# A change to a kernel

A Trainium2 kernel in raw Bass. Each change is traced through the code before it is run; then its result is given, and at the end why.

## The inputs

From the reference program:

~~~python
D_MODEL = 1024
BATCH = 1
SEQ = 512
DEPTH = 1
N_HEADS = 8
HEAD_DIM = 64
ATTN_WIDTH = N_HEADS * HEAD_DIM
KV_RANK = 128
IDX_HEADS = 8
IDX_DIM = 64
TOPK_MAX = 256
Q_BLOCK = 128
CHUNK = 128
GMLP_GROUPS = 4
GMLP_GROUP_DIM = 128
GMLP_WIDTH = GMLP_GROUPS * GMLP_GROUP_DIM
NUM_BUCKETS = 32
MAX_DISTANCE = 128
N_GROUPS = 4
EXPERTS_PER_GROUP = 8
N_EXPERTS = N_GROUPS * EXPERTS_PER_GROUP
TOP_K_INNER = 2
D_FF_EXPERT = 256
EPS = 1e-6
IN_SIZES = (ATTN_WIDTH, KV_RANK, IDX_HEADS * IDX_DIM, IDX_DIM, IDX_HEADS, GMLP_WIDTH, GMLP_WIDTH, D_MODEL, D_MODEL)
IN_COLS = ATTN_WIDTH + KV_RANK + IDX_HEADS * IDX_DIM + IDX_DIM + IDX_HEADS + 2 * GMLP_WIDTH + 2 * D_MODEL
DEPTH_2 = 2
N_HEADS_2 = 16
ATTN_WIDTH_2 = N_HEADS_2 * HEAD_DIM
DILATED_PATTERNS = ((128, 1), (512, 4), (2048, 16))
N_GROUPS_2 = len(DILATED_PATTERNS)
FOX_Q_BLOCK = 128
ROT_DIM = HEAD_DIM // 4
ROPE_THETA = 500000.0
D_FF = -(-8 * D_MODEL // (3 * 256)) * 256
RMS_EPS = 1e-6
NEG_INF = -1e30
def setup_inputs(seed=0):
    out = dict(first_inputs(seed))
    for name, value in second_inputs(seed + 1).items():
        if name != "x":
            out[name + "_2"] = value
    return out
def setup_inputs(seed=0):
    import zlib
    import numpy as np
    out = dict(_drawn_inputs(seed))
    spreads = {}
    factors = {'kv_norm_g': 4.367,
     'ln_v_g': 8.0,
     'ln_v_b': 5.228,
     'b_spatial': 8.0,
     'norm1_g': 3.17,
     'router_expert_b': 2.69,
     'final_norm_g': 4.301,
     'a_norm_2': 8.0,
     'b_norm_2': 6.675,
     'final_norm_2': 7.146,
     'ffn_norm_2': 5.805}
    for name, (base, spread) in spreads.items():
        noise = np.random.default_rng([zlib.crc32(name.encode()), seed]).standard_normal(out[name].shape)
        drawn = base * np.exp(spread * noise) if base else spread * noise
        out[name] = __import__('jax').numpy.asarray(drawn.astype(out[name].dtype))
    for name, factor in factors.items():
        out[name] = (out[name] * factor).astype(out[name].dtype)
    return out
~~~

## The kernel

This version passes the check below. Parts that the changes do not touch are left out, as marked.

~~~python
import concourse.bass as bass
from concourse import mybir
from contextlib import ExitStack
F32 = mybir.dt.float32
F32R = mybir.dt.float32r
I32 = mybir.dt.int32
ALU = mybir.AluOpType
ACT = mybir.ActivationFunctionType
AXX = mybir.AxisListType.X
P = 128
T = 512
NT = T // P
D = 1024
KD = D // P
HALF = 512
HH = 8
# ... lines 17 to 28 left out
BAND = T + P
# ... lines 30 to 33 left out
C_IDENT = 0
# ... lines 35 to 45 left out
C_COLS = C_SIN + 128
B_MISC, B_Q, B_QI, B_V, B_U, B_GATES = 0, 1, 3, 5, 7, 9
B_PROJ = 17
B_WOUT = 21
B_DIL = 25
B_AOUT = 61
B_FFN = [65, 115]
B_FOX = 99
# ... lines 54 to 56 left out
FF_CHUNK = [0, 8, 16]
FF_BLOCK = [0, 12, 24]
NORM_IN, NORM_MOE, NORM_A, NORM_F0, NORM_B, NORM_F1 = range(6)
def two_blocks_kernel(nc, a):
    ctx = ExitStack()
    def at(name, kb, shape, dt=F32):
        return nc.alloc_sbuf_tensor_at(name, shape, dt, offset=int((kb + 16) * 1024))
    X = at("X", 1, [P, NT, D])
    cst = at("cst", 17, [P, C_COLS])
# ... lines 66 to 100 left out
    w_low = at("w_low", 61, [P, 2, 2048], F32R)
    h_high = at("h_high", 77, [P, KD, T], F32R)
# ... lines 103 to 109 stand in the diff
    bs_b = at("bs_b", AR + 61, [P, 4, P])
    uT = at("uT", AR + 16, [P, 4, T])
# ... lines 112 to 122 left out
    relb_wide = at("relb_wide", AR + 54.25, [32, HH, P])
    onehot = at("onehot", AR + 58.5, [32, BAND])
# ... lines 125 to 142 left out
    both = at("both", AR + 13, [P, NT, NE])
# ... lines 144 to 183 left out
    ncb = at("ncb", AR + 24, [P, HH, T])
    o_high, o_low = h_high, h_low
# ... lines 186 to 192 left out
    fz = at("fz", AR + 93.75, [P, NT, 16])
    fm = at("fm", AR + 94, [P, NT, 16])
# ... lines 195 to 201 stand in the diff
    d_list = nc.dram_tensor("d_list", [SLOTS * R, 1], I32, kind="Internal").ap()
    d_o = nc.dram_tensor("d_o", [3, T, D], F32, kind="Internal").ap()
    d_lse = nc.dram_tensor("d_lse", [3, T, 16], F32, kind="Internal").ap()
    bank = [ctx.enter_context(nc.psum_tensor(f"bank{i}", [P, 512], F32)) for i in range(8)]
    G = bank[0:4]
    TB = bank[4:6]
    SB = bank[6:8]
    S3 = [bank[6], bank[7], bank[2]]
    T3 = [bank[4], bank[5], bank[3]]
    ident = cst[:, C_IDENT:C_IDENT + P]
    ones = cst[:, C_ONES:C_ONES + P]
# ... lines 213 to 220 left out
    band_vec_loaded = sem("band_vec_loaded")
# ... lines 222 to 224 left out
    low_done = sem("low_done")
# ... lines 226 to 235 left out
    turn_free = sem("turn_free")
    relb_wide_done = sem("relb_wide_done")
    band_psum = sem("band_psum")
    band_copied = sem("band_copied")
    band_stored = sem("band_stored")
    toep_loaded = sem("toep_loaded")
    in_out = sem("in_out")
    misc_copied = sem("misc_copied")
    in_evac = sem("in_evac")
# ... lines 245 to 248 left out
    ix_scores = sem("ix_scores")
# ... lines 250 to 282 left out
    rt_out = sem("rt_out")
# ... lines 284 to 316 left out
    dl_out = sem("dl_out")
# ... lines 318 to 332 left out
    ff_out = sem("ff_out")
    ff_silu = sem("ff_silu")
    ff_mul = sem("ff_mul")
    ff_high = sem("ff_high")
    ff_low = sem("ff_low")
# ... lines 338 to 350 left out
    fo_nc = sem("fo_nc")
    fo_ncb = sem("fo_ncb")
    fo_out = sem("fo_out")
# ... lines 354 to 372 left out
    def tokens(t, chunk, tile, order):
        if order == 0:
            return t[:, chunk, tile * P:(tile + 1) * P]
        return t[:, chunk, tile:T:NT]
    @block.sync
    def _(sp):
        def load(n, slot, pieces):
            if not isinstance(n, int) or n >= 2:
                sp.wait_ge(low_done, n - 1)
# ... lines 382 to 396 left out
        sp.dma_start(cst[:, :], a["table"]).then_inc(cst_loaded, 16)
# ... lines 398 to 400 left out
        load_tall(B_Q, w_in, 0)
        for dst, src in ((onehot[:, :], a["buckets"]), (relb[:, :], a["rel_bias"])):
            sp.dma_start(dst, src).then_inc(band_vec_loaded, 16)
# ... lines 404 to 411 stand in the diff
        sp.dma_start(w_uv[:, :], a["w_uv"][0].rearrange("r h d -> r (h d)")).then_inc(uk_loaded, 16)
        for i in range(2):
# ... lines 414 to 419 stand in the diff
                     a["b_spatial"][0].rearrange("g i -> (g i)").partition_broadcast(P)).then_inc(bs_loaded, 16)
        sp.wait_ge(band_stored, 16)
        for h in range(HH):
            flat = d_band[h, P - 1:P - 1 + P * (BAND - 1)].rearrange("(p m) -> p m", m=BAND - 1)
# ... lines 424 to 439 left out
        for half in range(2):
# ... lines 441 to 450 left out
        for k in range(2):
            sp.dma_start(d_rows[k * T:(k + 1) * T, :].rearrange("(t p) d -> p t d", p=P),
                         xn[:, :, :]).then_inc(rows_stored, 16)
# ... lines 454 to 463 left out
        def up(j, b):
            w_g, w_u = expert("w_gate", j), expert("w_up", j)
            if not isinstance(j, int) or j >= 2:
                sp.wait_ge(m_gu, j - 1)
            for q in range(2):
                dst = m_w[:, b, q, :].rearrange("p (k n) -> p k n", k=4)
                sp.dma_start(dst[:, :, 0:FE], w_g[:, 4 * q:4 * q + 4, :]).then_inc(m_up[b][q], 16)
                sp.dma_start(dst[:, :, FE:2 * FE], w_u[:, 4 * q:4 * q + 4, :]).then_inc(m_up[b][q], 16)
# ... lines 472 to 516 left out
        def ffn_loads(l):
            w_gu, w_dn = by_k(a["ffn_w_gu_2"][l]), a["ffn_w_down_2"][l]
            for r, chunks in enumerate(FF_ROUNDS):
                n0 = B_FFN[l] + FF_BLOCK[r]
# ... lines 521 to 527 left out
                for half in range(2):
                    for i in range(2):
                        n = n0 + chunks + 2 * half + i
                        k0, kn = FF_CHUNK[r] + 4 * i, min(4, chunks - 4 * i)
# ... lines 532 to 544 left out
        for hf in range(2):
# ... lines 546 to 554 left out
        for t in range(NT):
            sp.wait_ge(nm_rows, 7 * NT + t + 1)
            sp.dma_start(a["out"][0, t * P:(t + 1) * P, :], xn[:, t, :]).then_inc(out_stored, 16)
        sp.wait_ge(out_stored, 16 * NT)
    @block.tensor
    def _(pe):
        def phase_mark():
            pe.drain().then_inc(phase_done, 1)
        def phase_end(k):
            phase_mark()
            pe.wait_ge(phase_done, 3 * k)
        def pass3(out, sta, mov, start, stop):
            pe.matmul(out, sta[0], mov[0], start=start, stop=False)
            pe.matmul(out, sta[0], mov[1], start=False, stop=False)
            return pe.matmul(out, sta[1], mov[0], start=False, stop=stop)
        def weights(slot, k):
            return shaped(w_high, slot, k), shaped(w_low, slot, k)
        def block_ready(n):
            pe.wait_ge(low_done, n + 1)
        chunk = [0]
        def turn(tiles):
            m = chunk[0]
            chunk[0] += 1
            if m >= 2:
                pe.wait_ge(turn_free, m - 1)
# ... lines 580 to 589 stand in the diff
            for t in range(NT):
                if start and free is not None:
                    free(t)
                for k in range(kn):
                    sta = (tokens(act[0], k0 + k, t, order), tokens(act[1], k0 + k, t, order))
                    last = pass3(outs[t][:, :], sta, (wh[:, k, :], wl[:, k, :]), start and k == 0, stop and k == kn - 1)
                if stop:
                    last.then_inc(done, 1)
# ... lines 598 to 625 stand in the diff
                    last = pass3(G[(j0 + m) % 4][:, :], (wh[:, k, c], wl[:, k, c]),
                                 (h_high[:, k, :], h_low[:, k, :]), k == 0, k == KD - 1)
                if m == 0:
                    last.then_inc(in_out, 1)
# ... lines 630 to 651 stand in the diff
                if unit >= 2:
                    pe.wait_ge(ix_relu, unit - 1)
                rows = slice(DH * (h % 2), DH * (h % 2) + DH)
                pe.matmul(SB[unit % 2][:, 0:(qt + 1) * P], qiT[rows, h // 2, qt * P:(qt + 1) * P],
                          kiT[rows, 0:(qt + 1) * P], start=True, stop=True).then_inc(ix_scores, 1)
                unit += 1
        for i in range(2):
            tall(B_U + i, 16 + 2 * i).then_inc(in_out, 1)
        with pe.Fori(0, 2) as it:
            for c in range(2):
                n = B_GATES + c
                pe.wait_ge(low_done, 2 * it + n + 1)
                wh, wl = weights(n % 2, 8)
                for m in range(2):
                    j = 20 + 2 * c + m
                    pe.wait_ge(in_evac, 4 * it + j - 7)
                    for k in range(KD):
                        cc = slice(m * P, (m + 1) * P)
                        last = pass3(G[j % 4][:, :], (wh[:, k, cc], wl[:, k, cc]),
                                     (h_high[:, k, :], h_low[:, k, :]), k == 0, k == KD - 1)
                    last.then_inc(in_out, 1)
# ... lines 673 to 734 left out
        pe.wait_ge(turn_free, chunk[0])
        def late_gate(i):
# ... lines 737 to 741 left out
            wh, wl = weights(n % 2, 8)
            cc = slice((i % 2) * P, (i % 2 + 1) * P)
# ... lines 744 to 746 left out
            last.then_inc(in_out, 1)
# ... lines 748 to 752 left out
        pe.wait_ge(turn_free, chunk[0])
        pe.wait_ge(g_done, 1)
        phase_end(2)
        for b in range(4):
            block_ready(B_PROJ + b)
            wh, wl = weights((B_PROJ + b) % 2, 4)
            src0 = 0 if b % 2 == 0 else 4
            for m in range(4):
                if b:
                    pe.wait_ge(pj_free, 4 * (b - 1) + m + 1)
                for k in range(4):
                    cc = slice(m * P, (m + 1) * P)
                    last = pass3(G[m][:, :], (wh[:, k, cc], wl[:, k, cc]),
                                 (h_high[:, src0 + k, :], h_low[:, src0 + k, :]), k == 0, k == 3)
                last.then_inc(pj_out, 1)
        phase_mark()
        def rows_out(n0, act, out, free, before=None):
            for half in range(2):
                for kh in range(2):
                    if before and half == 0:
                        before(kh)
                    def wait_free(t):
                        if half:
                            pe.wait_ge(free, t + 1)
                        elif before:
                            pe.wait_ge(pj_free, 13 + t)
# ... lines 779 to 792 stand in the diff
                pe.matmul(SB[0][:, t * NE:(t + 1) * NE], ones if q < t else cst[:, C_TRIS:C_TRIS + P],
                          both[:, q, :], start=(q == 0), stop=(q == t))
        for q in range(NT):
            last = pe.matmul(SB[1][:, 0:NE], ones, both[:, q, :], start=(q == 0), stop=(q == NT - 1))
# ... lines 797 to 809 left out
        def up(j, b, uses, before):
            pe.wait_ge(m_xt, j + 1)
            for q in range(2):
                if q and before is not None:
                    turn_he()
                pe.wait_ge(m_up[b][q], 32 * uses)
                w = m_w[:, b, q, :].rearrange("p (k n) -> p k n", k=4)
                for k in range(4):
                    if q == 0 and k == 3 and before is not None:
                        pe.wait_ge(m_he, before + 1)
                    last = pe.matmul(G[b][0:R, :], xt[:, b, 4 * q + k, :], w[:, k, :],
                                     start=(q + k == 0), stop=(q == 1 and k == 3))
            last.then_inc(m_gu, 1)
# ... lines 823 to 841 left out
        up(1, 1, 1, 0)
        down(0, 0, 1, lambda: rows_come(1, 2))
        with pe.Fori(1, n_trips) as i:
            turn_rows(2 * i + 1, 1)
            up(2 * i, 0, i + 1, 2 * i - 1)
            down(2 * i - 1, 1, i, lambda: rows_come(0, i + 2))
            turn_rows(2 * i + 2, 0)
            up(2 * i + 1, 1, i + 1, 2 * i)
            down(2 * i, 0, i + 1, lambda: rows_come(1, i + 2))
        pe.wait_ge(m_he, 2 * n_trips)
        pe.matmul(SB[1][0:R, 0:R], ident[:, 0:R], ident[:, 0:R], start=True, stop=True)
        turn_he()
        down(2 * n_trips - 1, 1, n_trips)
        for q in range(2):
            pe.wait_ge(m_up[0][q], 32 * n_trips + 32)
# ... lines 857 to 865 stand in the diff
            if m >= 2:
                pe.wait_ge(dl_evac, m - 1)
            for kh in range(2):
                if t == 0:
                    block_ready(n + kh)
                wh, wl = weights((n + kh) % 2, 4)
                for k in range(4):
                    sta = [tokens(x, 4 * kh + k, t, min(v % 3, 1)) for x in hh]
                    last = pass3(G[2 + m % 2][:, :], sta, (wh[:, k, :], wl[:, k, :]),
                                 kh + k == 0, kh == 1 and k == 3)
# ... lines 876 to 882 stand in the diff
            g = v % 3
            pe.wait_ge(dl_rot, v + 1)
            if v:
                pe.wait_ge(at_copied, unit0)
            for kind in range(2):
                for m in range(4):
                    turn([qk[:, 4 * kind + t, m * P:(m + 1) * P] for t in range(NT)])
            pe.wait_ge(turn_free, chunk[0])
# ... lines 891 to 951 left out
        for c in range(KD):
            turn([xn[:, t, c * P:(c + 1) * P] for t in range(NT)])
        pe.wait_ge(turn_free, chunk[0])
        rows_out(B_AOUT, hh, ao_out, ao_free)
        phase_end(10)
        def swiglu(l):
            for r, chunks in enumerate(FF_ROUNDS):
                n0 = B_FFN[l] + FF_BLOCK[r]
                f0 = 22 * l + FF_CHUNK[r]
# ... lines 961 to 971 stand in the diff
                            for k in range(KD):
                                last = pass3(G[2 * c + m][:, :], (wh[:, k, cc], wl[:, k, cc]),
# ... lines 974 to 995 stand in the diff
                last = pass3(SB[0][:, t * 16:(t + 1) * 16], (tokens(h_high, k, t, 0), tokens(h_low, k, t, 0)),
                             (fw_high[:, k, :], fw_low[:, k, :]), k == 0, k == KD - 1)
        last.then_inc(fo_logit, 1)
        pe.wait_ge(fo_f, 1)
        for t in range(NT):
            for q in range(t + 1):
                last = pe.matmul(SB[1][:, t * 16:(t + 1) * 16], ones if q < t else cst[:, C_TRI:C_TRI + P],
# ... lines 1003 to 1005 left out
        for t in range(NT):
            last = pe.transpose(SB[0][0:16, t * P:(t + 1) * P], c_tok[:, t, :], ident)
        last.then_inc(fo_sel, 1)
        def project_fox(hf, i):
# ... lines 1010 to 1014 left out
            if kind < 2:
                if m % 2 == 0:
                    block_ready(n + m // 2)
                wh, wl = weights((n + m // 2) % 2, 8)
                cc = slice((m % 2) * P, (m % 2 + 1) * P)
# ... lines 1020 to 1022 left out
            else:
                for kh in range(2):
                    if m == 0:
                        block_ready(n + kh)
                    wh, wl = weights((n + kh) % 2, 4)
                    for k in range(4):
                        last = pass3(out[:, :], [tokens(x, 4 * kh + k, m, 0) for x in hh],
                                     (wh[:, k, :], wl[:, k, :]), kh + k == 0, kh == 1 and k == 3)
                    if kh == 0 and m == NT - 1:
                        last.then_inc(block_used, 1)
            last.then_inc(fo_out, 1)
        def out_fox(i):
            b, t = divmod(i, NT)
            n, kh = B_BOUT + b, b // 2
            if t == 0:
                block_ready(n)
            if i >= 2:
                pe.wait_ge(bo_free, i - 1)
            wh, wl = weights(n % 2, 4)
            for k in range(4):
# ... lines 1043 to 1055 stand in the diff
                   out_fox if hf else lambda i: project_fox(1, i), FOX_UNITS[hf])
            pe.wait_ge(at_done, 28 + NT * (hf + 1))
            pe.wait_ge(at_copied, 96 + 32 * (hf + 1))
            for m in range(4):
                turn([fo_tok[:, t, m * P:(m + 1) * P] for t in range(NT)])
        pe.wait_ge(turn_free, chunk[0])
        phase_end(12)
# ... lines 1063 to 1070 stand in the diff
    def _(act):
        def phase_mark():
            act.drain().then_inc(phase_done, 1)
        def phase_end(k):
            phase_mark()
            act.wait_ge(phase_done, 3 * k)
# ... lines 1077 to 1086 left out
        def norm_tile(q, t, ready, count):
            act.wait_ge(ready, count)
            act.activation(xn[:, t, :], X[:, t, :], ACT.Square, accum_out=ss[:, t:t + 1]).then_inc(nm_squares, 1)
            act.wait_ge(nm_mean, q + 1)
            act.activation(rms[:, t:t + 1], msq[:, t:t + 1], ACT.Sqrt).then_inc(nm_root, 1)
        chunk = [0]
# ... lines 1093 to 1113 left out
        chunk[0] += 1
        for c in range(KD):
            turned_high(h_high[:, c, :], gcol[:, 0, c:c + 1])
        act.wait_ge(in_out, 4)
# ... lines 1118 to 1124 stand in the diff
        for i in range(2):
            for m in range(2):
                take(4 + 2 * i + m, qT[:, 2 * i + m, :], ACT.Copy)
            ahead(B_Q + i)
        chunk[0] += 2
        for i in range(2):
            for m in range(2):
                take(8 + 2 * i + m, qiT[:, 2 * i + m, :], ACT.Copy)
# ... lines 1133 to 1138 stand in the diff
        unit = 0
        for qt in range(1, NT):
            for h in range(HH):
# ... lines 1142 to 1144 left out
                act.activation(sc[:, unit % 2, 0:(qt + 1) * P], SB[unit % 2][:, 0:(qt + 1) * P], ACT.Relu)\
# ... lines 1146 to 1151 left out
        with act.Fori(0, 2) as it:
            for c in range(2):
                for m in range(2):
                    j = 20 + 2 * c + m
                    act.wait_ge(in_out, 4 * it + j + 1)
# ... lines 1157 to 1193 left out
        def take_gate(i):
            act.wait_ge(in_out, 28 + i + 1)
# ... lines 1196 to 1253 left out
        for t in range(NT):
            norm_tile(2 * NT + 2 * t, t, y_summed, t + 1)
# ... lines 1256 to 1262 stand in the diff
            if t == NT - 1:
                half_read()
                ahead(n)
            act.wait_ge(dl_out, m + 1)
            dst = dV[:, v % 2, t, :] if kind == 2 else qk[:, 4 * kind + t, :]
            act.activation(dst, G[2 + m % 2][:, :], ACT.Copy).then_inc(dl_evac, 1)
        def next_block(v, i):
            if i % NT == NT - 1:
                ahead(B_DIL + (3 * v + i // NT) * 2 + 1)
# ... lines 1272 to 1321 left out
        def swiglu(l):
            for r, chunks in enumerate(FF_ROUNDS):
                n0 = B_FFN[l] + FF_BLOCK[r]
                f0 = 22 * l + FF_CHUNK[r]
                with act.Fori(0, chunks // 2) as i:
                    for c in range(2):
                        f = f0 + c + 2 * i
                        act.wait_ge(ff_out, f + 1)
                        act.activation(silu[:, c, :], G[2 * c][:, :], ACT.Silu).then_inc(ff_silu, 1)
                        split_high(None, (n0 + c) % 2, (n0 + c + 2) // 2 + 1 + i)
                        act.wait_ge(ff_mul, f + 1)
                        act.activation(act_high[:, bass.ds(c + 2 * i, 1), :],
                                       gu[:, c, :].rearrange("p (o n) -> p o n", o=1), ACT.Copy).then_inc(ff_high, 1)
                for half in range(2):
# ... lines 1336 to 1341 left out
                    act.wait_ge(ff_down_out, (3 * l + r) * 8 + 4 * (half + 1))
# ... lines 1343 to 1353 left out
        def empty_fox(hf, i):
# ... lines 1355 to 1359 left out
            act.wait_ge(fo_out, j + 1)
# ... lines 1361 to 1375 left out
        for hf in range(2):
# ... lines 1377 to 1390 left out
    def _(dve):
        def phase_mark():
            dve.drain().then_inc(phase_done, 1)
        def phase_end(k):
            phase_mark()
            dve.wait_ge(phase_done, 3 * k)
# ... lines 1397 to 1407 left out
        chunk = [0]
        highs = [0]
        def turned_low(dst, high, scale=None):
# ... lines 1411 to 1419 left out
            last.then_inc(turn_free, 1)
# ... lines 1421 to 1425 left out
        def norm_tile(q, t, dst, wide=None):
            dve.wait_ge(nm_squares, q + 1)
            dve.tensor_scalar(msq[:, t:t + 1], ss[:, t:t + 1], 1.0 / D, EPS, ALU.mult, ALU.add).then_inc(nm_mean, 1)
            dve.wait_ge(nm_root, q + 1)
            step(dve.reciprocal(rstd[:, t:t + 1], rms[:, t:t + 1]))
            if wide is None:
                last = dve.tensor_scalar(dst[:, t, :], X[:, t, :], rstd[:, t:t + 1], None, ALU.mult)
            else:
                last = dve.scalar_tensor_tensor(out=dst[:, t, :], in0=X[:, t, :], scalar=rstd[:, t:t + 1],
                                                in1=wide[:, :], op0=ALU.mult, op1=ALU.mult)
            last.then_inc(nm_rows, 1)
        def turned_norm(g):
            for c in range(KD):
                turned_low(h_low[:, c, :], h_high[:, c, :], None if g is None else gcol[:, g, c:c + 1])
        dve.memset(ones_col[:, :], 1.0)
# ... lines 1441 to 1447 stand in the diff
        for t in range(NT):
            dve.wait_ge(tile_loaded[t], 16)
            norm_tile(t, t, xn)
# ... lines 1451 to 1453 left out
        mul(ws_t[:, :, :], src[:, :].rearrange("p (g i) -> p g i", g=4),
            cst[:, C_TRI:C_TRI + P].unsqueeze(1).broadcast_to([P, 4, P])).then_inc(turn_free, 1)
        for c in range(KD):
            turned_low(h_low[:, c, :], h_high[:, c, :], gcol[:, 0, c:c + 1])
        for t in range(NT):
            dve.wait_ge(in_out, t + 1)
            dve.tensor_copy(misc[:, t, 0:192], G[t][:, 0:192])
            dve.tensor_copy(misc[:, t, 192:256], G[t][:, 128:192])
            dve.tensor_scalar(w_idx[:, t, :], G[t][:, 192:200], IDX_SCALE, None, ALU.mult).then_inc(misc_copied, 1)
        dve.wait_ge(misc_copied, NT)
        for t in range(NT):
            last = dve.tensor_tensor_reduce(sc[:, 0, t * P:(t + 1) * P], misc[:, t, 0:P], misc[:, t, 0:P],
                                            1.0, 0.0, ALU.mult, ALU.add, ss[:, t:t + 1])
        step(last)
        dve.tensor_scalar(msq[:, :], ss[:, :], 1.0 / P, EPS, ALU.mult, ALU.add).then_inc(ck_mean, 1)
        dve.wait_ge(act_step, 1)
        step(dve.reciprocal(rstd[:, :], rms[:, :]))
# ... lines 1471 to 1480 stand in the diff
            for h in range(HH):
                dve.wait_ge(ix_relu, unit + 1)
                w = w_idx[:, qt, h:h + 1]
                if h == 0:
                    last = dve.tensor_scalar(idx[:, qt, 0:k], sc[:, unit % 2, 0:k], w, None, ALU.mult)
                else:
                    dve.wait_ge(ix_added, unit)
                    last = dve.scalar_tensor_tensor(out=idx[:, qt, 0:k], in0=sc[:, unit % 2, 0:k], scalar=w,
                                                    in1=idx[:, qt, 0:k], op0=ALU.mult, op1=ALU.add)
                last.then_inc(ix_added, 1)
                unit += 1
        causal = cst[:, C_CAUSAL + 3 * P:C_CAUSAL + 4 * P]
# ... lines 1493 to 1509 left out
        dve.tensor_scalar(msq[:, :], ss[:, :], 1.0 / HALF, EPS, ALU.mult, ALU.add).then_inc(ln_var, 1)
# ... lines 1511 to 1520 left out
        for g in range(4):
            dve.wait_ge(gm_out, g + 1)
            add(sc[:, 0, :].rearrange("p (c i) -> p c i", c=NT), G[g][:, :].rearrange("p (c i) -> p c i", c=NT),
                bs_b[:, g, :].unsqueeze(1).broadcast_to([P, NT, P])).then_inc(gm_free, 1)
            dve.wait_ge(gm_free, g + 1)
            step(mul(uT[:, g, :], sc[:, 0, :], uT[:, g, :]))
        def attend(base, tile0, sc_, read, mask, out, deep=3, between=None, plan=()):
            def tile_end(t):
                dve.wait_ge(at_out, tile0 + t + 1)
                step(dve.reciprocal(rinv[:, HH * t:HH * t + HH], rsum[:, HH * t:HH * t + HH]))
                mul(out[:, t, :].rearrange("p (h d) -> p h d", h=HH),
                    G[t % 2][:, :].rearrange("p (h d) -> p h d", h=HH),
                    rinv[:, HH * t:HH * t + HH].unsqueeze(2).broadcast_to([P, HH, DH])).then_inc(at_done, 1)
            def unit(u):
# ... lines 1535 to 1543 left out
                dve.tensor_scalar(nmx[:, u:u + 1], mx[:, u:u + 1], -1.0, None, ALU.mult).then_inc(at_max, 1)
# ... lines 1545 to 1561 left out
        dve.wait_ge(in_out, 36)
        step(dve.tensor_copy(h_high[:, 4:8, :], uT[:, :, :]))
        sub(h_low[:, 4:8, :], uT[:, :, :], h_high[:, 4:8, :].bitcast(F32)).then_inc(g_done, 1)
# ... lines 1565 to 1579 left out
        def onto_x(out, free, r, wide=None):
            for half in range(2):
                for t in range(NT):
                    dve.wait_ge(out, 4 * half + t + 1)
# ... lines 1584 to 1594 left out
        for t in range(NT):
            dve.wait_ge(rt_out, t + 1)
# ... lines 1597 to 1720 left out
        for t in range(NT):
            dve.wait_ge(tile_loaded[t], 48)
            step(dve.scalar_tensor_tensor(out=X[:, t, :], in0=y_in[:, 0, t, :], scalar=gate_w[:, 0, t:t + 1],
                                          in1=X[:, t, :], op0=ALU.mult, op1=ALU.add))
            dve.scalar_tensor_tensor(out=X[:, t, :], in0=y_in[:, 1, t, :], scalar=gate_w[:, 1, t:t + 1],
                                     in1=X[:, t, :], op0=ALU.mult, op1=ALU.add).then_inc(y_summed, 1)
            dve.wait_ge(y_summed, t + 1)
            norm_tile(2 * NT + 2 * t, t, X, gw1)
# ... lines 1729 to 1735 stand in the diff
            dve.wait_ge(dl_evac, 12 * v + 8)
            qv = qk[:, :, :].rearrange("p a (h d) -> p a h d", h=HH)
            x1, x2 = qv[:, :, :, 0:8], qv[:, :, :, 8:16]
            cos = cst[:, C_COS + 64 * order:C_COS + 64 * order + 64].rearrange("p (a f) -> p a f", f=8)\
                .unsqueeze(2).broadcast_to([P, 8, 8, 8])
            sin = cst[:, C_SIN + 64 * order:C_SIN + 64 * order + 64].rearrange("p (a f) -> p a f", f=8)\
                .unsqueeze(2).broadcast_to([P, 8, 8, 8])
# ... lines 1743 to 1750 left out
        for v in range(6):
            g = v % 3
            for m in range(8):
                src = turned_chunk()
                dst = dqT[:, m, :] if m < 4 else dkT[:, m - 4, :]
                dve.tensor_copy(dst, src[:, :]).then_inc(turn_free, 1)
# ... lines 1757 to 1760 left out
            def tile_end(t):
# ... lines 1762 to 1765 left out
                mul(o_st[:, t, :].rearrange("p (h d) -> p h d", h=HH),
                    G[t % 2][:, :].rearrange("p (h d) -> p h d", h=HH),
                    rinv[:, HH * t:HH * t + HH].unsqueeze(2).broadcast_to([P, HH, DH])).then_inc(at_done, 1)
            for u in range(units):
# ... lines 1770 to 1778 left out
                dve.scalar_tensor_tensor(out=view, in0=SB[u % 2][:, :].rearrange("p (e w) -> p e w", e=hu),
                                         scalar=SCALE, in1=cst[:, m0:m0 + w].unsqueeze(1).broadcast_to([P, hu, w]),
                                         op0=ALU.mult, op1=ALU.add).then_inc(at_read, 1)
# ... lines 1782 to 1809 left out
        for t in range(NT):
# ... lines 1811 to 1816 left out
            add(xn[:, t, :], xn[:, t, :], og[:, t % 2, 2, :]).then_inc(mg_done, 1)
# ... lines 1818 to 1821 left out
        def swiglu(l):
            for r, chunks in enumerate(FF_ROUNDS):
                f0 = 22 * l + FF_CHUNK[r]
                with dve.Fori(0, chunks // 2) as i:
                    for c in range(2):
                        f = f0 + c + 2 * i
                        dve.wait_ge(ff_silu, f + 1)
                        mul(gu[:, c, :], silu[:, c, :], G[2 * c + 1][:, :]).then_inc(ff_mul, 1)
                        dve.wait_ge(ff_high, f + 1)
                        sub(act_low[:, bass.ds(c + 2 * i, 1), :], gu[:, c, :].rearrange("p (o n) -> p o n", o=1),
                            act_high[:, bass.ds(c + 2 * i, 1), :].bitcast(F32)).then_inc(ff_low, 1)
                for half in range(2):
                    outs = bank[4:8] if half == 0 else bank[0:4]
                    for t in range(NT):
                        dve.wait_ge(ff_down_out, (3 * l + r) * 8 + 4 * half + t + 1)
# ... lines 1837 to 1849 left out
        step(add(fz[:, :, :], SB[0][:, 0:64].rearrange("p (t h) -> p t h", h=16),
                 fb[:, :].unsqueeze(1).broadcast_to([P, NT, 16])))
        dve.scalar_tensor_tensor(out=fm[:, :, :], in0=fz[:, :, :], scalar=-1.0, in1=fz[:, :, :],
                                 op0=ALU.mult, op1=ALU.min).then_inc(fo_e_in, 1)
# ... lines 1854 to 1857 left out
        dve.tensor_copy(c_tok[:, :, :], SB[1][:, 0:64].rearrange("p (t h) -> p t h", h=16)).then_inc(fo_ct, 1)
        dve.wait_ge(fo_sel, 1)
        step(dve.tensor_copy(cT[:, :], SB[0][0:16, :]))
        def add_fox(i):
            b, t = divmod(i, NT)
            dve.wait_ge(bo_out, i + 1)
            x = X[:, t, 512 * (b % 2):512 * (b % 2) + 512]
            if i >= 8:
# ... lines 1866 to 1881 stand in the diff
                                                in1=psum, op0=ALU.add, op1=ALU.add)
            attend(96 + 32 * hf, 28 + NT * hf, fsc, read_decayed,
                   lambda t, k: cst[:, C_CAUSAL + T - k:C_CAUSAL + T], fo_tok, 2,
                   add_fox, FOX_UNITS[1] if hf else ())
            for m in range(4):
                turned_low(o_low[:, 4 * hf + m, :], o_high[:, 4 * hf + m, :])
        phase_end(12)
        for i in range(8, 16):
            add_fox(i)
            if i >= 12:
                norm_tile(6 * NT + i - 12, i - 12, xn)
# ... lines 1893 to 1897 left out
    def _(pool):
        def split_low(n, slot):
            pool.wait_ge(high_done, n + 1)
            pool.tensor_tensor(out=w_low[:, slot, :], in0=raw[:, slot, :], in1=w_high[:, slot, :].bitcast(F32),
                               op=ALU.subtract).then_inc(low_done, 1)
# ... lines 1903 to 1937 left out
        def step(j, b, first=False):
# ... lines 1939 to 1953 left out
        for v in range(6):
            hf, g = divmod(v, 3)
# ... lines 1956 to 2020 left out
~~~

## The check

Each version is built for the chip and then run in the instruction-level simulator with its race detector on. The run must end, and the outputs must be finite and agree with the reference within bounds. A version can fail by a data race, a semaphore race, a deadlock, NaN or inf, wrong values, a read of memory that it has not written, or a refusal by the build. The simulator fills memory that was never written with NaN and refuses most reads of bytes that still belong to an earlier tile.

## Change 1, to the kernel above

~~~diff
--- before.py
+++ after.py
@@ -103,7 +103,7 @@
     h_low = at("h_low", 93, [P, KD, T], F32R)
     AR = 109
     xn = at("xn", AR + 80, [P, NT, D])
-    band = at("band", AR, [P, HH, BAND])
+    band = at("band", AR + 16, [P, HH, BAND])
     qT = at("qT", AR, [P, 4, T])
     qiT = at("qiT", AR + 8, [P, 4, T])
     PT = at("PT", AR + 94, [P, 2, T])
@@ -195,7 +195,7 @@
     fe = at("fe", AR + 94.25, [P, NT, 16])
     c_tok = at("c_tok", AR + 94.5, [P, NT, 16])
     cT = at("cT", AR + 94.75, [16, T])
-    sel16 = at("sel16", AR + 96.75, [16, P])
+    sel16 = at("sel16", AR + 96.75, [16, 2, P])
     d_band = nc.dram_tensor("d_band", [HH, P * BAND], F32, kind="Internal").ap()
     d_rows = nc.dram_tensor("d_rows", [2 * T, D], F32, kind="Internal").ap()
     d_y = nc.dram_tensor("d_y", [2 * T, D], F32, kind="Internal").ap()
@@ -404,8 +404,6 @@
         for dst, src in ((lng[:, :], a["ln_v_g"]), (lnb[:, :], a["ln_v_b"])):
             sp.dma_start(dst, src.partition_broadcast(P)).then_inc(ln_loaded, 16)
         sp.dma_start(ws_raw[:, :, :], a["w_spatial"][0].rearrange("g i j -> i g j")).then_inc(ws_loaded, 16)
-        sp.wait_ge(band_copied, 2 * HH)
-        sp.dma_start(d_band.rearrange("h (p m) -> p h m", p=P), band[:, :, :]).then_inc(band_stored, 16)
         load_tall(B_Q + 1, w_in, 256)
         sp.wait_ge(nm_rows, NT)
         sp.dma_start(w_uk[:, :], a["w_uk"][0].rearrange("r h d -> r (h d)")).then_inc(uk_loaded, 16)
@@ -414,6 +412,8 @@
             load_tall(B_QI + i, w_in, 640 + 256 * i)
         for i in range(2):
             load_wide(B_V + i, w_in, 4 * i, 1736)
+        sp.wait_ge(band_copied, 2 * HH)
+        sp.dma_start(d_band.rearrange("h (p m) -> p h m", p=P), band[:, :, :]).then_inc(band_stored, 16)
         for i in range(2):
             load_tall(B_U + i, w_in, 1224 + 256 * i)
         sp.dma_start(bs_b[:, :, :].rearrange("p g i -> p (g i)"),
@@ -580,10 +580,15 @@
             for t, src in enumerate(tiles):
                 last = pe.transpose(TB[m % 2][:, t * P:(t + 1) * P], src, ident)
             last.then_inc(turned, 1)
-        def turn_norm(r):
+        def turn_norm(r, product):
             pe.wait_ge(nm_rows, NT * (r + 1))
-            for c in range(KD):
-                turn([xn[:, t, c * P:(c + 1) * P] for t in range(NT)])
+            first = chunk[0]
+            for c in range(KD + 2):
+                if c >= 2:
+                    pe.wait_ge(turn_free, first + c - 1)
+                    product(c - 2)
+                if c < KD:
+                    turn([xn[:, t, c * P:(c + 1) * P] for t in range(NT)])
         def by_rows(n, mov_k, act, k0, kn, outs, free, done, start, stop, order=0):
             block_ready(n)
             wh, wl = weights(n % 2, mov_k)
@@ -598,28 +603,20 @@
             if not stop:
                 last.then_inc(block_used, 1)
         pe.wait_ge(cst_loaded, 16)
-        pe.wait_ge(band_vec_loaded, 32)
-        pe.wait_ge(relb_wide_done, 1)
-        for h in range(HH):
-            if h:
-                pe.wait_ge(band_copied, 2 * h)
-            pe.matmul(SB[0][:, 0:T], relb_wide[:, h, :], onehot[:, 0:T], start=True, stop=True)
-            pe.matmul(SB[1][:, 0:P], relb_wide[:, h, :], onehot[:, T:BAND], start=True, stop=True)\
-              .then_inc(band_psum, 1)
         pe.wait_ge(ws_loaded, 16)
         turn([ws_raw[:, g, :] for g in range(4)])
-        turn_norm(0)
-        pe.wait_ge(turn_free, chunk[0])
         hh = (h_high, h_low)
         def in_free(j):
             if 4 <= j < 8:
                 pe.wait_ge(misc_copied, j - 3)
             elif j >= 8:
                 pe.wait_ge(in_evac, j - 7)
-        def tall(n, j0):
+        def tall(n, j0, before=None):
             block_ready(n)
             wh, wl = weights(n % 2, 8)
             for m in range(2):
+                if before:
+                    before(m)
                 in_free(j0 + m)
                 for k in range(KD):
                     c = slice(m * P, (m + 1) * P)
@@ -630,22 +627,33 @@
             return last
         block_ready(B_MISC)
         wh, wl = weights(0, 8)
-        for t in range(NT):
-            for k in range(KD):
+        def misc_product(k):
+            for t in range(NT):
                 last = pass3(G[t][:, 0:200], (tokens(h_high, k, t, 0), tokens(h_low, k, t, 0)),
                              (wh[:, k, 0:200], wl[:, k, 0:200]), k == 0, k == KD - 1)
-            last.then_inc(in_out, 1)
+                if k == KD - 1:
+                    last.then_inc(in_out, 1)
+        turn_norm(0, misc_product)
+        def bias_row(h):
+            if h:
+                pe.wait_ge(band_copied, 2 * h)
+            pe.matmul(SB[0][:, 0:T], relb_wide[:, h, :], onehot[:, 0:T], start=True, stop=True)
+            pe.matmul(SB[1][:, 0:P], relb_wide[:, h, :], onehot[:, T:BAND], start=True, stop=True)\
+              .then_inc(band_psum, 1)
+        pe.wait_ge(band_vec_loaded, 32)
+        pe.wait_ge(relb_wide_done, 1)
         for i in range(2):
-            tall(B_Q + i, 4 + 2 * i).then_inc(in_out, 1)
+            tall(B_Q + i, 4 + 2 * i, lambda m: bias_row(2 * i + m)).then_inc(in_out, 1)
         pe.wait_ge(ck_root, 1)
         turn([misc[:, t, 0:P] for t in range(NT)])
         turn([misc[:, t, P:2 * P] for t in range(NT)])
         for i in range(2):
-            tall(B_QI + i, 8 + 2 * i).then_inc(in_out, 1)
+            tall(B_QI + i, 8 + 2 * i, lambda m: bias_row(4 + 2 * i + m)).then_inc(in_out, 1)
         for kh in range(2):
             by_rows(B_V + kh, 4, hh, 4 * kh, 4, G, lambda t: in_free(12 + t), in_out, kh == 0, kh == 1)
         pe.wait_ge(turn_free, chunk[0])
         pe.wait_ge(in_evac, 8)
+        pe.wait_ge(band_copied, 2 * HH)
         unit = 0
         for qt in range(1, NT):
             for h in range(HH):
@@ -779,14 +787,14 @@
                     by_rows(n0 + 2 * half + kh, 4, act, 4 * kh, 4, G, wait_free, out, kh == 0, kh == 1)
         rows_out(B_WOUT, (merged_high, merged_low), wo_out, wo_free, lambda kh: pe.wait_ge(pj_low, 4 * kh + 4))
         phase_end(4)
-        turn_norm(1)
-        pe.wait_ge(turn_free, chunk[0])
         pe.wait_ge(rt_low_done, 1)
-        for t in range(NT):
-            for k in range(KD):
+        def router(k):
+            for t in range(NT):
                 last = pass3(G[t][:, 0:36], (tokens(h_high, k, t, 0), tokens(h_low, k, t, 0)),
                              (rt_high[:, k, :], rt_low[:, k, :]), k == 0, k == KD - 1)
-            last.then_inc(rt_out, 1)
+                if k == KD - 1:
+                    last.then_inc(rt_out, 1)
+        turn_norm(1, router)
         pe.wait_ge(rt_both, 1)
         for t in range(NT):
             for q in range(t + 1):
@@ -857,9 +865,7 @@
             last = pe.matmul(SB[1][0:R, 0:R], ident[:, 0:R], m_w[:, 0, q, 0:R], start=True, stop=True)
         phase_end(6)
         phase_end(7)
-        turn_norm(3)
-        pe.wait_ge(turn_free, chunk[0])
-        phase_end(8)
+        phase_mark()
         def project(v, i):
             kind, t = divmod(i, NT)
             n, m = B_DIL + (v * 3 + kind) * 2, 12 * v + i
@@ -876,7 +882,17 @@
                 if kh == 0 and t == NT - 1:
                     last.then_inc(block_used, 1)
             last.then_inc(dl_out, 1)
-        for i in range(12):
+        def first_two(c):
+            if c % 4 == 0:
+                block_ready(B_DIL + c // 4)
+            wh, wl = weights((B_DIL + c // 4) % 2, 4)
+            for t in range(2):
+                last = pass3(G[2 + t][:, :], [tokens(x, c, t, 0) for x in hh],
+                             (wh[:, c % 4, :], wl[:, c % 4, :]), c == 0, c == KD - 1)
+                if c == KD - 1:
+                    last.then_inc(dl_out, 1)
+        turn_norm(3, first_two)
+        for i in range(2, 12):
             project(0, i)
         unit0 = 32
         for v in range(6):
@@ -961,11 +977,23 @@
                 down0 = (3 * l + r) * 8
                 if r:
                     pe.wait_ge(ff_down_free, down0)
+                def first_block(k):
+                    if k == 0:
+                        pe.wait_ge(low_done, n0 + 1)
+                        if f0:
+                            pe.wait_ge(ff_mul, f0 - 1)
+                    wh, wl = weights(n0 % 2, 8)
+                    for m in range(2):
+                        cc = slice(m * P, (m + 1) * P)
+                        last = pass3(G[m][:, :], (wh[:, k, cc], wl[:, k, cc]), (h_high[:, k, :], h_low[:, k, :]),
+                                     k == 0, k == KD - 1)
+                    if k == KD - 1:
+                        last.then_inc(ff_out, 1)
                 def up(i, peeled):
-                    for c in range(2):
+                    for c in range(1 if peeled else 0, 2):
                         pe.wait_ge(low_done, n0 + c + 1 + 2 * i)
                         wh, wl = weights((n0 + c) % 2, 8)
-                        if not peeled:
+                        if not peeled or f0:
                             pe.wait_ge(ff_mul, f0 + c - 1 + 2 * i)
                         for m in range(2):
                             cc = slice(m * P, (m + 1) * P)
@@ -974,22 +1002,35 @@
                                              (h_high[:, k, :], h_low[:, k, :]), k == 0, k == KD - 1)
                             if m == 1:
                                 last.then_inc(ff_out, 1)
-                up(0, f0 == 0)
+                if r == 0:
+                    turn_norm(4 + 2 * l, first_block)
+                else:
+                    for k in range(KD):
+                        first_block(k)
+                up(0, True)
                 with pe.Fori(1, chunks // 2) as i:
                     up(i, False)
-                pe.wait_ge(ff_low, f0 + chunks)
                 for half in range(2):
                     outs = bank[4:8] if half == 0 else bank[0:4]
                     for i in range(2):
                         n = n0 + chunks + 2 * half + i
                         kn = min(4, chunks - 4 * i)
+                        if half == 0:
+                            pe.wait_ge(ff_low, f0 + 4 * i + kn)
                         by_rows(n, 4, (act_high, act_low), 4 * i, kn, outs, None, ff_down_out, i == 0, i == 1)
-        turn_norm(4)
-        pe.wait_ge(turn_free, chunk[0])
         swiglu(0)
         phase_end(11)
-        turn_norm(5)
-        pe.wait_ge(turn_free, chunk[0])
+        def first_fox(k):
+            if k == 0:
+                block_ready(B_FOX)
+            wh, wl = weights(B_FOX % 2, 8)
+            for m in range(2):
+                cc = slice(m * P, (m + 1) * P)
+                last = pass3(G[2 + m][:, :], (wh[:, k, cc], wl[:, k, cc]), (h_high[:, k, :], h_low[:, k, :]),
+                             k == 0, k == KD - 1)
+                if k == KD - 1:
+                    last.then_inc(fo_out, 1)
+        turn_norm(5, first_fox)
         pe.wait_ge(fo_lowd, 1)
         for t in range(NT):
             for k in range(KD):
@@ -1043,13 +1084,13 @@
                 last = pass3(G[2 + i % 2][:, :], [tokens(x, 4 * kh + k, t, 0) for x in (o_high, o_low)],
                              (wh[:, k, :], wl[:, k, :]), k == 0, k == 3)
             last.then_inc(bo_out, 1)
-        for i in range(12):
+        for i in range(2, 12):
             project_fox(0, i)
         for hf in range(2):
             for h in range(HH):
-                pe.wait_ge(fo_nc, (HH + 1) * hf + h + 1)
-                pe.matmul(SB[h % 2][:, :], sel16[:, :], cT[:, :], start=True, stop=True).then_inc(fo_ncb, 1)
-            pe.wait_ge(fo_nc, (HH + 1) * (hf + 1))
+                pe.wait_ge(fo_nc, 2 * HH * hf + (h + 1 if h < 2 else 2 * h))
+                pe.matmul(SB[h % 2][:, :], sel16[:, h % 2, :], cT[:, :], start=True, stop=True).then_inc(fo_ncb, 1)
+            pe.wait_ge(fo_nc, 2 * HH * (hf + 1))
             pe.wait_ge(fo_evac, 12 * (hf + 1))
             pe.wait_ge(turn_free, chunk[0])
             attend(96 + 32 * hf, 28 + NT * hf, fqT[hf], fkT[hf], fV[hf], fsc, fPT, 2,
@@ -1063,8 +1104,6 @@
         for i in range(8, 16):
             out_fox(i)
         phase_end(13)
-        turn_norm(6)
-        pe.wait_ge(turn_free, chunk[0])
         swiglu(1)
         phase_end(14)
     @block.scalar
@@ -1118,7 +1157,6 @@
         ahead(B_MISC)
         act.wait_ge(ck_mean, 1)
         act.activation(rms[:, :], msq[:, :], ACT.Sqrt).then_inc(act_step, 1)
-        act.wait_ge(band_stored, 16)
         def take(j, dst, func):
             act.wait_ge(in_out, j + 1)
             act.activation(dst, G[j % 4][:, :], func).then_inc(in_evac, 1)
@@ -1133,6 +1171,7 @@
             ahead(B_QI + i)
         half_read()
         ahead(B_V)
+        act.wait_ge(band_stored, 16)
         for t in range(NT):
             take(12 + t, vtok[:, t, :], ACT.Gelu_apprx_tanh)
         ahead(B_V + 1)
@@ -1256,7 +1295,7 @@
             norm_tile(2 * NT + 2 * t + 1, t, nm_rows, 2 * NT + 2 * t + 1)
         phase_end(7)
         turned_norm(2)
-        phase_end(8)
+        phase_mark()
         def empty_group(v, i):
             kind, t = divmod(i, NT)
             n, m = B_DIL + (3 * v + kind) * 2, 12 * v + i
@@ -1441,7 +1480,7 @@
         dve.wait_ge(band_vec_loaded, 32)
         dve.tensor_copy(relb_wide[:, :, :], relb[:, :].unsqueeze(2).broadcast_to([32, HH, P]))\
            .then_inc(relb_wide_done, 1)
-        for h in range(HH):
+        def bias_row(h):
             dve.wait_ge(band_psum, h + 1)
             dve.tensor_copy(band[:, h, 0:T], SB[0][:, :]).then_inc(band_copied, 1)
             dve.tensor_copy(band[:, h, T:BAND], SB[1][:, 0:P]).then_inc(band_copied, 1)
@@ -1471,10 +1510,14 @@
         for t in range(NT):
             last = dve.tensor_scalar(misc[:, t, 0:P], misc[:, t, 0:P], rstd[:, t:t + 1], None, ALU.mult)
         last.then_inc(ck_root, 1)
+        for h in range(4):
+            bias_row(h)
         src = turned_chunk()
         dve.tensor_scalar(ckvT[:, :], src[:, :], kvg[:, 0:1], None, ALU.mult).then_inc(turn_free, 1)
         src = turned_chunk()
         dve.tensor_copy(kiT[:, :], src[:, :]).then_inc(turn_free, 1)
+        for h in range(4, HH):
+            bias_row(h)
         unit = 0
         for qt in range(1, NT):
             k = (qt + 1) * P
@@ -1729,7 +1772,7 @@
             norm_tile(2 * NT + 2 * t + 1, t, xn)
         phase_end(7)
         turned_norm(2)
-        phase_end(8)
+        phase_mark()
         stored = [dl_stored0, dl_stored1]
         def rotate(v):
             order = min(v % 3, 1)
@@ -1866,16 +1909,20 @@
                 dve.wait_ge(bo_free, i - 7)
             add(x, G[2 + i % 2][:, :], x).then_inc(bo_free, 1)
         for hf in range(2):
+            def select(h):
+                n = HH * hf + h
+                if n >= 2:
+                    dve.wait_ge(fo_ncb, n - 1)
+                dve.tensor_copy(sel16[:, h % 2, :], cst[0:16, C_IDENT + n:C_IDENT + n + 1].broadcast_to([16, P]))\
+                   .then_inc(fo_nc, 1)
+            select(0)
+            select(1)
             for h in range(HH):
-                n = HH * hf + h
-                if n:
-                    dve.wait_ge(fo_ncb, n)
-                dve.tensor_copy(sel16[:, :], cst[0:16, C_IDENT + n:C_IDENT + n + 1].broadcast_to([16, P]))\
-                   .then_inc(fo_nc, 1)
-                dve.wait_ge(fo_ncb, n + 1)
-                last = dve.tensor_scalar(ncb[:, h, :], SB[h % 2][:, :], -1.0, None, ALU.mult)
-            last.then_inc(fo_nc, 1)
-            dve.wait_ge(fo_nc, (HH + 1) * (hf + 1))
+                dve.wait_ge(fo_ncb, HH * hf + h + 1)
+                dve.tensor_scalar(ncb[:, h, :], SB[h % 2][:, :], -1.0, None, ALU.mult).then_inc(fo_nc, 1)
+                if h + 2 < HH:
+                    select(h + 2)
+            dve.wait_ge(fo_nc, 2 * HH * (hf + 1))
             def read_decayed(dst, psum, t, h, k, hf=hf):
                 n = HH * hf + h
                 return dve.scalar_tensor_tensor(out=dst, in0=ncb[:, h, 0:k], scalar=c_tok[:, t, n:n + 1],
~~~

### Trace

1. Hunks in order.
 - `band` (20 KiB) moves from AR to AR+16.
 - `sel16` becomes `[16, 2, P]`.
 - On SP, the band store moves behind the B_V loads.
 - `turn_norm(r, product)` interleaves transposes (TB) with products.
 - On PE, bias rows (SB) move into `tall`, misc products go per k, and `band_copied` is awaited before the index scores.
 - The router goes per k, with `rt_low_done` awaited first.
 - Phase 8 becomes a mark on PE, ACT and DVE. `first_two` replaces projects 0 and 1.
 - `swiglu` gets `first_block` and a split `ff_low` wait; `first_fox` replaces fox projects 0 and 1.
 - `fo_nc` is recounted on PE and DVE.
 - ACT's `band_stored` wait moves to just before `vtok`.
 - DVE's bias rows split into 0–3 and 4–7.

2. Space. `band` is 8·640·4 = 20480 B, so it covers AR+16 to AR+36. `sel16` needs 1024 B per partition, AR+96.75 to AR+97.75. With AR = 109 and the 16 KiB scratch that ends at 222.75 KiB, or 228096 B, against 229376 B. `PT` already ends at AR+98, so the bound holds.

3. Who else uses AR+16..36? `qT` and `qiT` end at AR+16, so ACT's `take(4..11)` no longer touches `band`. `uT` (AR+16..24) is written after the `vtok` takes, which follow `act.wait_ge(band_stored, 16)`. Do `sc` and `idx` writes in the index loop need a wait? ACT's Relu into `sc` follows that same wait in program order, and DVE's `idx` write waits `ix_relu`. Both therefore follow the store wherever they lie. The offsets of `misc`, `ckvT`, `kiT`, `w_uk` and `ws_t` are left out.

4. `relb_wide` covers AR+54.25..58.25 and `onehot` AR+58.5..61; both now live until row 7. `bs_b` starts at AR+61 and touches neither. SP's `w_uk` load loses the `band_copied` wait ahead of it and keeps `nm_rows`; its offset is not printed.

5. Bias rows and a possible cycle. PE issues row 0, then B_Q's first group. Row 1 waits `band_copied` 2, which DVE gives after `ck_root`. DVE reaches `ck_root` from `in_out` 4 and ACT's Sqrt, and both precede row 1. Rows 2 and 3 wait 4 and 6. PE then waits `ck_root` and issues chunks 9 and 10; chunk 9 needs `turn_free` 8, already reached in the norm, and chunk 10 needs 9, met by chunk 8. DVE finishes rows 0–3 from matmuls issued earlier, then takes both chunks, then rows 4–7. Row 4 waits 8, and row 7 waits 14. No cycle appears here.

6. Does SP's new order block B_V? Load 6 waits `low_done` 5, meaning blocks 0–4 are split. The band store then waits 16 copies, which need block 4 and nothing loaded later. ACT's `ahead(B_V)` may need block 7, loaded after the store is issued; the 16 copies do not depend on that ACT point, since ACT's takes 8–11 come earlier. The `band_stored` wait is then met. Before SB is reused for index scores, `pe.wait_ge(band_copied, 2 * HH)` orders DVE's last reads.

7. `turn_norm`. With `first` = 1, c=2 waits `turn_free` 2, so norm chunk 0 is in `h_low`; c=9 waits 9, so chunk 7 is. `turned_low` increments last and uses the high half, so both halves are ready. The removed full `turn_free` wait is reproduced by c=9. Misc groups interleave over G[0..3], one group per bank. The Trainium skill's PSUM page says `first_mm` clears only its own bank's bits, so partial sums survive.

8. Closures: `misc_product` reads `wh, wl` bound to slot 0 and runs before any rebinding; `tall` binds its own. The `lambda m` uses the current `i` at once.

9. Router: `G[t]` groups are separate and `rt_out` rises in t order at k=7. `rt_low_done` is now awaited ahead of the transposes. If its producer stood behind the norm's turned chunks on DVE or ACT, this would lock; the producer's lines are left out.

10. Phase 8. PE marks after waiting 21, so its 22nd increment cannot stand in for another engine's seventh. What did the barrier guard? ACT writes `qk` only after `dl_out`, raised at c=7 of `first_two`, after every `xn` transpose in PE order; matmuls complete in program order per the skill's TensorE page. DVE's `rotate` waits `dl_evac`.

11. `first_two`: blocks 25 and 26 are used at c=0 and c=4, banks G[2] and G[3], with `dl_out` raised twice. Project 2 then waits `dl_evac` 1. Could block 26 be split only after ACT's turned norm? If so, PE at c=4 would stop before transposes 6 and 7. The printed `empty_group` calls `ahead(n)` for n=25. `swiglu`'s `split_high` treats block `n0 + c + 2` after chunk c; on that pattern `ahead(25)` concerns 27, and 25 and 26 come earlier. The body of `ahead` and the initial splits there are left out, so this remains the likeliest hidden trouble.

12. `swiglu`. For l=0, r=0: `first_block` raises `ff_out` to 1, and peeled c=1 raises it to 2 on G[2], G[3]. For f0=8, waits are `ff_mul` 7 and then 8, as in the former formula. For f0=22 they are 21 and 22, already met. Down i=0 waits `ff_low` f0+4; i=1 waits f0+8, or f0+6 when chunks is 6. Half 0 writes banks 4–7, while late chunks still occupy banks 0–3. TB was released by the c=9 wait. Half 1 enters banks 0–3 after every chunk's `ff_low`.

13. `first_fox` gives `fo_out` 1 and 2 from block 99. `project_fox` starts at i=2, which requests the next block at m=2. Phase 11 precedes the writes to G[2], G[3].

14. `fo_nc` per half: select 0 =1, select 1 =2, ncb 0 =3, select 2 =4, ncb 1 =5, select 3 =6, up to select 7 =14, ncb 6 =15, ncb 7 =16. PE waits 1, 2, 4, 6, …, 14, then 16. At h=2 the count 4 includes ncb 0, so SB[0] has been read. `select(2)` waits `fo_ncb` 1, so matmul 0 is done with its half of `sel16`. For the second half, select n=8 waits 7 and n=9 waits 8; PE waits 17 and 18. DVE reaches these after its attend reads of SB. The copy keeps shape `[16, P]`, legal in SBUF.

15. Weighing: all visible counts, banks and orders close. Riskiest is the moved `band`, closed for `vtok`, `sc`, `idx` and `uT` by `act.wait_ge(band_stored, 16)` before the `vtok` takes. Remaining doubt lies in unseen offsets and in producers behind `rt_low_done` and block 26, where a deadlock would be the form. The forecast is a pass.

Verdict before the run: it passes the check (chance of passing: 75 in 100).

### Result

The version passed the check.

## Why change 1 passed

A near version failed with a data race:

~~~text
PsumBankConflict: PSUM bank conflict (core 0): PE WRITE(bank6) and the earlier DVE READ(bank6) both use PSUM bank 6, partitions 0-31, and nothing orders them: the earlier instruction is DVE instruction #66 and engine PE is only synchronized with DVE instructions through #65.
Prior Instruction I-13032 : DVE TensorCopy wait:S[band_psum]>=8 out=[dt.float32@band_81_set+4480:[[5120, 128], [1, 512]]] in=[dt.float32@bank6_set:[[512, 128], [1, 512]]]  update:S[band_copied]++1
[cut]
~~~

From that version to this one:

~~~diff
--- before.py
+++ after.py
@@ -654,4 +654,5 @@
         pe.wait_ge(turn_free, chunk[0])
         pe.wait_ge(in_evac, 8)
+        pe.wait_ge(band_copied, 2 * HH)
         unit = 0
         for qt in range(1, NT):
~~~

The place where it could most easily have broken is PSUM bank 6, `SB[0]`. `bias_row(7)` now issues inside `tall(B_QI + 1, ...)`, and the first index-score matmul writes `SB[0]` soon after. The line that keeps them apart is `pe.wait_ge(band_copied, 2 * HH)`: 16 copies, two for each of eight rows.

The near version lacks only that line. Its message names a DVE TensorCopy that waits `S[band_psum]>=8`, which is row 7's read of bank 6, against a PE write to bank 6. PE is synchronized "through #65". Likely #65 is row 6's second copy, since row 7's matmuls waited `band_copied` 14.

The other waits there do not cover row 7. DVE gives the last `turn_free` at `kiT`, before rows 4–7. `in_evac` 8 comes from takes 4–11, which on ACT now precede `act.wait_ge(band_stored, 16)`.

In the earlier kernel DVE copied all rows before the norm, so the later `turn_free` waits covered them. ACT's `band_stored` wait also stood before the first take.

The deciding rule is in the message and in the Trainium skill's PSUM page: two engines must not touch one bank and quadrant unordered.

On a chip. No chip run of this version is shown, and a pass in the simulator leaves that open.

The trace in hindsight. The forecast was right. Step 6 decided it: it named `pe.wait_ge(band_copied, 2 * HH)` as ordering "DVE's last reads" before SB is reused, the very line the near version drops. Step 15 ranked the `band` move as riskiest, while the near run shows the bank reuse failing.

Recounted: row 7 waits 14, `fo_nc` reaches 16 per half, and `ff_low` waits end at f0+8 or f0+6.

Steps 4, 6, 7, 9 and 11 rested partly on left-out lines: offsets, `ahead`, `turned_low`, the producer of `rt_low_done`. Step 11's "on that pattern" was a guess. The pass settles in the simulator that neither `rt_low_done` nor block 26 deadlocks.

To carry over. When PSUM work by one engine moves later past another engine's semaphore increments, recheck which wait still covers its last read before the bank is rewritten. A wait met by an earlier instruction of that engine does not cover it.
